# Reordering the last two experts of the MoE pipeline so that the final hidden product precedes the previous expert's output product, on all engines

A Trainium2 kernel in raw Bass, reviewed for correctness before it was run.

## The reference

~~~python
import jax, jax.numpy as jnp
from jax import lax
import numpy as np
D_MODEL = 1024
BATCH = 1
SEQ = 256
DEPTH = 1
DEC_BATCH = 1
DEC_SEQ = 256
PAST_LEN = 128
GRID_W = 64
NA_HEADS = 8
NA_HEAD_DIM = 64
NA_WIDTH = NA_HEADS * NA_HEAD_DIM
NA_ROWS = 8
NA_COLS = 16
NA_KEY_COLS = 2 * NA_COLS
SG_WIDTH = 512
SG_GROUPS = 4
SG_GROUP_DIM = SG_WIDTH // SG_GROUPS
SG_CHUNK = 128
CV_WIDTH = 512
CV_KERNEL = 31
IN_WIDTH = 3 * NA_WIDTH + 2 * SG_WIDTH + 2 * CV_WIDTH
SPLIT_POINTS = (NA_WIDTH, 2 * NA_WIDTH, 3 * NA_WIDTH, 3 * NA_WIDTH + SG_WIDTH,
                3 * NA_WIDTH + 2 * SG_WIDTH, 3 * NA_WIDTH + 2 * SG_WIDTH + CV_WIDTH)
N_BRANCH = 3
N_EXPERTS = 16
N_GROUPS = 4
EXPERTS_PER_GROUP = N_EXPERTS // N_GROUPS
TOP_K = 2
EXPERT_FF = 512
ALPHA = (2 * DEPTH) ** 0.25
BETA = (8 * DEPTH) ** -0.25
LN_EPS = 1e-5
NEG_INF = -1e30
kernel_name = "hybrid_na_sgmlp_conv_moe_encoder"
def layer_norm(x, g, b):
    xf = x.astype(jnp.float32)
    mu = jnp.mean(xf, axis=-1, keepdims=True)
    var = jnp.mean(jnp.square(xf - mu), axis=-1, keepdims=True)
    y = (xf - mu) * lax.rsqrt(var + LN_EPS) * g.astype(jnp.float32) + b.astype(jnp.float32)
    return y.astype(x.dtype)
def neighbourhood_attention(q, k, v, rpb):
    B, L, H, Dh = q.shape
    rows = L // GRID_W
    wr = min(NA_ROWS, rows)
    n_cb = GRID_W // NA_COLS
    r = np.arange(rows)
    key_rows = np.clip(r - wr // 2, 0, rows - wr)[:, None] + np.arange(wr)
    q_cols = np.arange(GRID_W).reshape(n_cb, NA_COLS)
    key_cols = (np.clip(q_cols[:, 0] - NA_COLS // 2, 0, GRID_W - NA_KEY_COLS)[:, None]
                + np.arange(NA_KEY_COLS))
    col_start = np.clip(q_cols - NA_COLS // 2, 0, GRID_W - NA_COLS)
    kc = key_cols[:, None, :]
    col_valid = (kc >= col_start[:, :, None]) & (kc < col_start[:, :, None] + NA_COLS)
    row_off = key_rows - r[:, None] + NA_ROWS - 1
    col_off = np.clip(kc - q_cols[:, :, None] + NA_COLS - 1, 0, 2 * NA_COLS - 2)
    bias = rpb.astype(jnp.float32)[:, row_off[:, None, None, :, None], col_off[None, :, :, None, :]]
    qg = q.reshape(B, rows, n_cb, NA_COLS, H, Dh)
    kg = k.reshape(B, rows, GRID_W, H, Dh)[:, key_rows[:, None, :, None], key_cols[None, :, None, :]]
    vg = v.reshape(B, rows, GRID_W, H, Dh)[:, key_rows[:, None, :, None], key_cols[None, :, None, :]]
    s = jnp.einsum('brjqhd,brjwkhd->bhrjqwk', qg * (Dh ** -0.5), kg).astype(jnp.float32) + bias
    s = jnp.where(col_valid[:, :, None, :], s, NEG_INF)
    p = jax.nn.softmax(s, axis=(-2, -1)).astype(v.dtype)
    o = jnp.einsum('bhrjqwk,brjwkhd->brjqhd', p, vg)
    return o.reshape(B, L, H * Dh)
def token_mixer(x, w_in, b_in, w_gate, b_gate, rpb, w_a_o, sg_ln_g, sg_ln_b, w_s, b_s, w_b_o,
                conv_w, conv_b, cv_ln_g, cv_ln_b, w_c_o, w_o, b_o):
    B, L, D = x.shape
    z = x @ w_in + b_in
    q, k, v, u_sg, v_sg, glu_a, glu_g = jnp.split(z, SPLIT_POINTS, axis=-1)
    hd = (B, L, NA_HEADS, NA_HEAD_DIM)
    a = neighbourhood_attention(q.reshape(hd), k.reshape(hd), v.reshape(hd), rpb) @ w_a_o
    u = jax.nn.gelu(u_sg)
    vs = layer_norm(jax.nn.gelu(v_sg), sg_ln_g, sg_ln_b)
    vs = vs.reshape(B, L // SG_CHUNK, SG_CHUNK, SG_GROUPS, SG_GROUP_DIM)
    sv = jnp.einsum('gts,bnsgc->bntgc', w_s, vs) + b_s.T[:, :, None]
    bb = (u * sv.reshape(B, L, SG_WIDTH)) @ w_b_o
    h = glu_a * jax.nn.sigmoid(glu_g)
    h = lax.conv_general_dilated(h, conv_w[:, None, :], window_strides=(1,), padding='SAME',
                                 dimension_numbers=('NWC', 'WIO', 'NWC'),
                                 feature_group_count=CV_WIDTH) + conv_b
    c = jax.nn.silu(layer_norm(h, cv_ln_g, cv_ln_b)) @ w_c_o
    g = jax.nn.sigmoid((x @ w_gate + b_gate).astype(jnp.float32)).astype(x.dtype)
    g = g.reshape(B, L, N_BRANCH, D)
    merged = g[:, :, 0] * a + g[:, :, 1] * bb + g[:, :, 2] * c
    return merged @ w_o + b_o
def grouped_moe(x, w_router, b_router, w_e1, w_e3, w_e2):
    B, L, D = x.shape
    xt = x.reshape(B * L, D)
    s = jax.nn.sigmoid((xt @ w_router).astype(jnp.float32))
    sb = (s + b_router.astype(jnp.float32)).reshape(-1, N_GROUPS, EXPERTS_PER_GROUP)
    group_score = lax.top_k(sb, TOP_K)[0].sum(-1)
    gmask = jnp.argmax(group_score, axis=-1)[:, None] == jnp.arange(N_GROUPS)
    masked = jnp.where(gmask[:, :, None], sb, -jnp.inf).reshape(-1, N_EXPERTS)
    _, idx = lax.top_k(masked, TOP_K)
    w = jnp.take_along_axis(s, idx, axis=-1)
    w = w / jnp.sum(w, axis=-1, keepdims=True)
    gates = jnp.sum(jax.nn.one_hot(idx, N_EXPERTS, dtype=jnp.float32) * w[..., None], axis=1).astype(x.dtype)
    y = jnp.zeros_like(xt)
    for e in range(N_EXPERTS):
        h = jax.nn.silu(xt @ w_e1[e]) * (xt @ w_e3[e])
        y = y + gates[:, e:e + 1] * (h @ w_e2[e])
    return y.reshape(B, L, D)
def run_trunk(x, emb_ln_g, emb_ln_b, w_in, b_in, w_gate, b_gate, rpb, w_a_o, sg_ln_g, sg_ln_b,
              w_s, b_s, w_b_o, conv_w, conv_b, cv_ln_g, cv_ln_b, w_c_o, w_o, b_o, ln1_g, ln1_b,
              w_router, b_router, w_e1, w_e3, w_e2, ln2_g, ln2_b):
    x = layer_norm(x, emb_ln_g, emb_ln_b)
    for l in range(DEPTH):
        m = token_mixer(x, w_in[l], b_in[l], w_gate[l], b_gate[l], rpb[l], w_a_o[l], sg_ln_g[l], sg_ln_b[l],
                        w_s[l], b_s[l], w_b_o[l], conv_w[l], conv_b[l], cv_ln_g[l], cv_ln_b[l], w_c_o[l],
                        w_o[l], b_o[l])
        x = layer_norm(ALPHA * x + m, ln1_g[l], ln1_b[l])
        f = grouped_moe(x, w_router, b_router, w_e1[l], w_e3[l], w_e2[l])
        x = layer_norm(ALPHA * x + f, ln2_g[l], ln2_b[l])
    return x
def setup_inputs(seed: int = 0) -> dict:
    key = jax.random.key(seed)
    ks = iter(jax.random.split(key, 40))
    def nrm(shape, scale):
        return jax.random.normal(next(ks), shape, jnp.float32) * scale
    D = D_MODEL
    x_prompt = nrm((BATCH, SEQ, D), 1.0)
    x_sample = nrm((DEC_BATCH, DEC_SEQ, D), 1.0)
    emb_ln_g = 1.0 + nrm((D,), 0.02)
    emb_ln_b = nrm((D,), 0.02)
    col_scale = jnp.concatenate([jnp.ones((2 * NA_WIDTH,), jnp.float32),
                                 jnp.full((NA_WIDTH,), BETA, jnp.float32),
                                 jnp.ones((2 * SG_WIDTH + 2 * CV_WIDTH,), jnp.float32)])
    w_in = nrm((DEPTH, D, IN_WIDTH), D ** -0.5) * col_scale
    b_in = nrm((DEPTH, IN_WIDTH), 0.02)
    w_gate = nrm((DEPTH, D, N_BRANCH * D), D ** -0.5)
    b_gate = nrm((DEPTH, N_BRANCH * D), 0.02)
    rpb = nrm((DEPTH, NA_HEADS, 2 * NA_ROWS - 1, 2 * NA_COLS - 1), 0.1)
    w_a_o = nrm((DEPTH, NA_WIDTH, D), NA_WIDTH ** -0.5)
    sg_ln_g = 1.0 + nrm((DEPTH, SG_WIDTH), 0.02)
    sg_ln_b = nrm((DEPTH, SG_WIDTH), 0.02)
    w_s = nrm((DEPTH, SG_GROUPS, SG_CHUNK, SG_CHUNK), 0.5 * SG_CHUNK ** -0.5)
    b_s = 1.0 + nrm((DEPTH, SG_GROUPS, SG_CHUNK), 0.01)
    w_b_o = nrm((DEPTH, SG_WIDTH, D), SG_WIDTH ** -0.5)
    conv_w = nrm((DEPTH, CV_KERNEL, CV_WIDTH), CV_KERNEL ** -0.5)
    conv_b = nrm((DEPTH, CV_WIDTH), 0.02)
    cv_ln_g = 1.0 + nrm((DEPTH, CV_WIDTH), 0.02)
    cv_ln_b = nrm((DEPTH, CV_WIDTH), 0.02)
    w_c_o = nrm((DEPTH, CV_WIDTH, D), CV_WIDTH ** -0.5)
    w_o = nrm((DEPTH, D, D), BETA * D ** -0.5)
    b_o = nrm((DEPTH, D), 0.02)
    ln1_g = 1.0 + nrm((DEPTH, D), 0.02)
    ln1_b = nrm((DEPTH, D), 0.02)
    w_router = nrm((D, N_EXPERTS), D ** -0.5)
    b_router = nrm((N_EXPERTS,), 0.01)
    w_e1 = nrm((DEPTH, N_EXPERTS, D, EXPERT_FF), D ** -0.5)
    w_e3 = nrm((DEPTH, N_EXPERTS, D, EXPERT_FF), D ** -0.5)
    w_e2 = nrm((DEPTH, N_EXPERTS, EXPERT_FF, D), BETA * EXPERT_FF ** -0.5)
    ln2_g = 1.0 + nrm((DEPTH, D), 0.02)
    ln2_b = nrm((DEPTH, D), 0.02)
    return {"x_prompt": x_prompt, "x_sample": x_sample, "emb_ln_g": emb_ln_g, "emb_ln_b": emb_ln_b,
            "w_in": w_in, "b_in": b_in, "w_gate": w_gate, "b_gate": b_gate, "rpb": rpb, "w_a_o": w_a_o,
            "sg_ln_g": sg_ln_g, "sg_ln_b": sg_ln_b, "w_s": w_s, "b_s": b_s, "w_b_o": w_b_o,
            "conv_w": conv_w, "conv_b": conv_b, "cv_ln_g": cv_ln_g, "cv_ln_b": cv_ln_b, "w_c_o": w_c_o,
            "w_o": w_o, "b_o": b_o, "ln1_g": ln1_g, "ln1_b": ln1_b, "w_router": w_router,
            "b_router": b_router, "w_e1": w_e1, "w_e3": w_e3, "w_e2": w_e2, "ln2_g": ln2_g, "ln2_b": ln2_b}
def reference(x_prompt, x_sample, emb_ln_g, emb_ln_b, w_in, b_in, w_gate, b_gate, rpb, w_a_o,
              sg_ln_g, sg_ln_b, w_s, b_s, w_b_o, conv_w, conv_b, cv_ln_g, cv_ln_b, w_c_o, w_o, b_o,
              ln1_g, ln1_b, w_router, b_router, w_e1, w_e3, w_e2, ln2_g, ln2_b):
    weights = (emb_ln_g, emb_ln_b, w_in, b_in, w_gate, b_gate, rpb, w_a_o, sg_ln_g, sg_ln_b,
               w_s, b_s, w_b_o, conv_w, conv_b, cv_ln_g, cv_ln_b, w_c_o, w_o, b_o, ln1_g, ln1_b,
               w_router, b_router, w_e1, w_e3, w_e2, ln2_g, ln2_b)
    y_prompt = run_trunk(x_prompt, *weights)
    y_sample = run_trunk(x_sample, *weights)
    return (y_prompt, y_sample)
_drawn_inputs = setup_inputs
def setup_inputs(seed=0):
    import zlib
    import numpy as np
    out = dict(_drawn_inputs(seed))
    spreads = {}
    factors = {'b_gate': 4.28,
     'rpb': 3.386,
     'sg_ln_g': 8.0,
     'sg_ln_b': 6.225,
     'b_s': 4.319,
     'cv_ln_g': 3.726,
     'cv_ln_b': 3.226,
     'ln2_g': 2.932,
     'ln2_b': 2.769}
    for name, (base, spread) in spreads.items():
        noise = np.random.default_rng([zlib.crc32(name.encode()), seed]).standard_normal(out[name].shape)
        drawn = base * np.exp(spread * noise) if base else spread * noise
        out[name] = __import__('jax').numpy.asarray(drawn.astype(out[name].dtype))
    for name, factor in factors.items():
        out[name] = (out[name] * factor).astype(out[name].dtype)
    return out
~~~

## The kernel before

This version passed the check below.

Parts that the change does not touch are left out, as marked.

~~~python
from contextlib import ExitStack
import concourse.bass as bass
from concourse import mybir
P = 128
F32 = mybir.dt.float32
F32R = mybir.dt.float32r
I32 = mybir.dt.int32
ALU = mybir.AluOpType
ACT = mybir.ActivationFunctionType
AX = mybir.AxisListType
D = 1024
DC = D // P
T = 512
TT = T // P
SEQ = 256
W = 512
WC = W // P
GRID = 64
ROWS = SEQ // GRID
QCOLS = 16
KCOLS = 32
WINDOW = (0, 8, 24, 32)
PATTERN = (0, 1, 1, 2)
SHIFT = (0, -8, -16)
TAPS = 31
HALO = TAPS // 2
EXPERTS = 16
SLOTS = 128
FF = 512
ALPHA = 2.0 ** 0.25
EPS = 1e-5
QSCALE = 64 ** -0.5
RAW = 6
MORE = 6
RING = RAW + 3 * MORE
SPLIT = 3
M_SPLIT = 4
M_AHEAD = M_SPLIT - 1
UNIT = 1024
C_IDENT, C_BEFORE, C_IOTA, C_ONES = 0, 128, 256, 384
C_TOKEN = 512
C_HIGHER = 516
C_MASK = 532
C_ALL = C_MASK + 3 * KCOLS
V_IN, V_GATE, V_CONVB, V_CVG, V_CVB, V_EMBG, V_EMBB = 0, 28, 52, 56, 60, 64, 72
V_LN1G, V_LN1B, V_ALL = 80, 88, 96
U_GLU, U_V, U_VSG, U_QK, U_USG = 0, 8, 12, 16, 24
U_MERGE = 28
U_LAST = U_MERGE + 24
U_WO = U_LAST + 12
R_CONV = 2
U_MOE = U_WO + 8
U_OVER = U_MOE + 12 * EXPERTS
class Banks:
# ... lines 55 to 58 left out
    def loop(self, times, units, uses):
        used, full = list(self.used), list(self.full)
        for name, bank, unit in uses:
            self.at[name] = [bank, used[bank], full[bank], unit, units]
            used[bank] += 1
            full[bank] += unit is None
        for name, bank, _ in uses:
            self.at[name] += [used[bank] - self.used[bank], full[bank] - self.full[bank]]
        self.used = [a + (b - a) * times for a, b in zip(self.used, used)]
        self.full = [a + (b - a) * times for a, b in zip(self.full, full)]
def plan_banks():
# ... lines 70 to 107 left out
    for n in range(2):
        for t in range(TT):
            b.use(("mixed", n, t), 4 * n + t, U_WO + 4 * n + 3 if n == 0 or t == TT - 1 else None)
    b.use("router_bias", 3)
    for t in range(TT):
# ... lines 113 to 116 left out
    return b
M_H1, M_H3, M_Y, M_XT, M_HT, M_INFO = 0, 1, 2, 4, 6, 7
def encoder_layer(nc, A, out_prompt, out_sample):
    banks = plan_banks()
    ctx = ExitStack()
    m_used, m_full = list(banks.used), list(banks.full)
    def sem(name):
        return ctx.enter_context(nc.semaphore(name))
    x0_dram = nc.dram_tensor("x0_scratch", (T, D), F32).ap()
    v_dram = nc.dram_tensor("v_scratch", (T, W), F32).ap()
    rpb_dram = nc.dram_tensor("rpb_scratch", (QCOLS, A["rpb"].shape[1] * A["rpb"].shape[2] * A["rpb"].shape[3]),
                              F32).ap()
    x1_dram = nc.dram_tensor("x1_scratch", (T, D), F32).ap()
    y_dram = nc.dram_tensor("y_scratch", (2 * T, D), F32).ap()
    def sb(stack, name, shape, dt=F32):
        return stack.enter_context(nc.sbuf_tensor(name, [P] + shape, dt))
# ... lines 133 to 247 left out
    slot_none = sb(moe, "slot_none", [1])
    slot_info = sb(moe, "slot_info", [2, 2])
    slot_kept = sb(moe, "slot_kept", [2, 2])
    w_hi_more = sb(moe, "w_hi_more", [M_SPLIT - SPLIT, UNIT], F32R)
    w_lo_more = sb(moe, "w_lo_more", [M_SPLIT - SPLIT, UNIT], F32R)
    xg = sb(moe, "xg", [2, D])
    xgT_hi = sb(moe, "xgT_hi", [2, DC, SLOTS], F32R)
    xgT_lo = sb(moe, "xgT_lo", [2, DC, SLOTS], F32R)
    h_silu = sb(moe, "h_silu", [FF])
    h = sb(moe, "h", [FF])
    hT_hi = sb(moe, "hT_hi", [4, SLOTS], F32R)
    hT_lo = sb(moe, "hT_lo", [4, SLOTS], F32R)
    y = sb(moe, "y", [2, D])
    raw_late = sb(moe, "raw_late", [MORE, UNIT])
    psum = [ctx.enter_context(nc.psum_tensor(f"bank{b}", [P, 512], F32)) for b in range(8)]
# ... lines 263 to 317 left out
    scaled = sem("scaled")
    x1_ready = [sem(f"x1_ready{t}") for t in range(TT)]
    x1_stored = sem("x1_stored")
    router_scaled = sem("router_scaled")
    selected = sem("selected")
    routed = sem("routed")
    flag_ready = sem("flag_ready")
    onehot_ready = sem("onehot_ready")
    token_ready = sem("token_ready")
    rows_ready = sem("rows_ready")
    gathered = [sem(f"gathered{q}") for q in range(2)]
    xg_hi = sem("xg_hi")
    hT_hi_done = sem("hT_hi_done")
    y_stored = [sem(f"y_stored{q}") for q in range(2)]
    all_stored = sem("all_stored")
    lower_stored = sem("lower_stored")
    first_loaded = [sem(f"first_loaded{t}") for t in range(TT)]
    second_loaded = [sem(f"second_loaded{t}") for t in range(TT)]
    y_summed = sem("y_summed")
    final_step = sem("final_step")
    last_centred = sem("last_centred")
    out_ready = sem("out_ready")
    out_stored = sem("out_stored")
    def nth(j, per=0, i=None):
        return j if i is None or not per else i * per + j
    def bank(name):
        return psum[banks.at[name][0]]
    def filled(name, i=None):
        b, _, full, unit, units, _, more = banks.at[name]
        if unit is None:
            return psum_full[b], nth(full + 1, more, i)
        return unit_used, nth(unit + 1, units, i)
    def empty(name, i=None):
        b, used, _, _, _, more, _ = banks.at[name]
        return psum_free[b], nth(used, more, i)
    def drained(name, i=None):
        b, used, _, _, _, more, _ = banks.at[name]
        return psum_free[b], nth(used + 1, more, i)
    def frees(name):
        return psum_free[banks.at[name][0]]
    def fills(name):
        return psum_full[banks.at[name][0]]
    def ring_slot(j):
        return (j - U_MOE) % RING if j < U_OVER else (j - U_OVER) % (RING // 2)
    def raw_slot(j):
        if j < U_MOE:
            return raw[:, j % RAW, :]
        s = ring_slot(j)
        return (raw_more, raw, raw_late, raw_rows)[s // MORE][:, s % MORE, :]
    def raw_there(j, per=0, i=None):
# ... lines 368 to 370 left out
        before = U_MOE // RAW if s // MORE == 1 else 0
        if j < U_OVER:
            turn, ring = (j - U_MOE) // RING, RING
        else:
            turn, ring = (U_OVER - U_MOE) // RING + (j - U_OVER) // (RING // 2), RING // 2
        at = s % MORE if s // MORE == 1 else RAW + (s if s < MORE else s - RAW)
        return raw_loaded[at], nth(16 * (before + turn + 1), 16 * per // ring, i)
# ... lines 378 to 419 left out
    def _(sp):
        def load(j, source, n, per=0, i=None):
            if RAW <= j < U_MOE:
                sp.wait_ge(lo_cast, nth(j - RAW + 1, per, i))
            if U_MOE + MORE <= j < U_MOE + 2 * MORE or j >= U_OVER:
                sp.wait_ge(lo_cast, nth(j - RAW - MORE + 1, per, i))
            elif j >= U_MOE + RING:
# ... lines 427 to 437 left out
        for t in range(TT):
            x = (A["x_prompt"], A["x_sample"])[t // 2][0]
            sp.dma_start(x_in[:, t, :], x[tokens_of(t % 2), :]).then_inc(x_loaded[t], 16)
        copy, heads, table_row = rpb_dram.shape[1], A["rpb"].shape[2] * A["rpb"].shape[3], A["rpb"].shape[3]
        def load_bias(h2, hp, qr):
            for pat, j in ((0, 0), (1, 1), (2, 3)):
                at = (2 * hp + h2) * heads + (7 - qr) * table_row + 15 + SHIFT[pat]
                source = bass.AP(tensor=rpb_dram.tensor, offset=rpb_dram.offset + at,
                                 ap=[[copy - 1, QCOLS], [table_row, ROWS], [1, KCOLS]])
                rows = slice(64 * h2 + QCOLS * qr, 64 * h2 + QCOLS * (qr + 1))
                sp.dma_start(bias[rows, hp, j, :].rearrange("p (r c) -> p r c", r=ROWS), source).then_inc(
# ... lines 449 to 486 left out
        for n in range(2):
            for k in range(4):
                load(U_WO + 4 * n + k, w_o[:, 2 * k:2 * k + 2, n * 512:(n + 1) * 512], 512)
        def load_expert(kind, j, e, per=0, i=None):
            for k in range(4):
                if kind == 2:
                    source = w_e2[:, e, 2 * (k % 2):2 * (k % 2) + 2, (k // 2) * 512:(k // 2 + 1) * 512]
                else:
                    source = (w_e1 if kind == 1 else w_e3)[:, e, 2 * k:2 * k + 2, :]
                if i is not None:
                    source = source.rearrange("p e c n -> p (e c) n")
                load(j + k, source, 512, per, i)
        load_expert(1, U_MOE, 0)
        load_expert(3, U_MOE + 4, 0)
        load_expert(1, U_MOE + 8, 1)
        load_expert(2, U_MOE + 12, 0)
        load_expert(3, U_MOE + 16, 1)
        load_expert(1, U_MOE + 20, 2)
        with sp.Fori(0, 6) as i:
            for q in range(2):
                j = U_MOE + 24 + 12 * q
                load_expert(2, j, bass.ds(i * 2 + (q + 1), 1), 24, i)
                load_expert(3, j + 4, bass.ds(i * 2 + (q + 2), 1), 24, i)
                load_expert(1, j + 8, bass.ds(i * 2 + (q + 3), 1), 24, i)
        j = U_MOE + 24 + 12 * 12
        load_expert(2, j, 13)
        load_expert(3, j + 4, 14)
        load_expert(1, j + 8, 15)
        load_expert(2, j + 12, 14)
        load_expert(3, j + 16, 15)
        load_expert(2, j + 20, 15)
        def load_first():
            for t in range(TT):
                sp.dma_start(y_first[:, t, :], y_dram[tokens_of(t), :]).then_inc(first_loaded[t], 16)
        sp.wait_ge(flag_ready, 1)
        with sp.register("over_sp") as reg:
            sp.reg_load(reg, overflow[0:1, 0:1])
            with sp.If(sp.snap(reg) > 0):
                with sp.Fori(0, EXPERTS) as e:
                    for b in range(3):
                        j = U_OVER + 12 * b
                        load_expert(1, j, bass.ds(e, 1), 36, e)
                        load_expert(3, j + 4, bass.ds(e, 1), 36, e)
                        load_expert(2, j + 8, bass.ds(e, 1), 36, e)
                sp.wait_ge(all_stored, 1)
                load_first()
            with sp.Else():
                sp.wait_ge(lower_stored, 1)
                load_first()
        sp.wait_ge(all_stored, 1)
        for t in range(TT):
            sp.dma_start(y_second[:, t, :], y_dram[T + t * P:T + (t + 1) * P, :]).then_inc(second_loaded[t], 16)
        for t in range(TT):
# ... lines 540 to 544 left out
    def _(act):
# ... lines 546 to 554 left out
        def cast_hi(j, per=0, i=None):
# ... lines 556 to 560 left out
            elif j >= SPLIT:
                act.wait_ge(unit_used, nth(j - SPLIT + 1, per, i))
            act.copy(hi_slot(j), raw_slot(j)).then_inc(hi_cast, 1)
        for t in range(TT):
            act.wait_ge(rstd_ready, t + 1)
# ... lines 566 to 568 left out
        for c in range(DC + 1):
# ... lines 570 to 575 left out
            if c % 2:
                act.wait_ge(x0T_full, c)
                act.copy(xT_hi[:, c - 1, :], conv[:, (c - 1) % WC, :]).then_inc(x0T_hi_act, 1)
            if c == 1:
                cast_hi(1)
# ... lines 581 to 605 left out
        def copy_probsT(g):
            act.wait_ge(*filled(("probsT", g)))
            if g:
                act.wait_ge(*filled(("attended", g - 1)))
            act.copy(probsT[:], bank(("probsT", g))[:]).then_inc(frees(("probsT", g)), 1)
        def split_attended(g):
            act.wait_ge(*filled(("attended", g)))
            for h2 in range(2):
                rows = slice(64 * h2, 64 * h2 + 64)
                o = act.copy(attended_in(branch_hi[0], g, rows), attended_out(g, h2, rows))
            o.then_inc(attn_hi, 1)
        def gated_chunk_hi(c):
            act.wait_ge(gated, c + 1)
            act.copy(branch_hi[1][:, c, :], tmp[:, c % 2, :]).then_inc(gated_hi, 1)
        for u in range(U_MERGE + 1):
            if u < U_MERGE:
# ... lines 622 to 628 left out
            if u > U_USG:
                gated_chunk_hi(u - U_USG - 1)
            if u < U_V and u % 2:
                glu(u // 2)
            if U_QK <= u < U_USG:
# ... lines 634 to 648 left out
        def open_gate(r, n, d):
            if n < 2 and r:
                act.wait_ge(*drained(("branch", r - 1, n, d)))
            elif n == 2 and r < 2:
                act.wait_ge(*drained(("branch", 3, r, d)))
            elif n == 2:
# ... lines 655 to 659 left out
        def merged_hi_rows(r):
            for c in (2 * r, 2 * r + 1):
                act.wait_ge(merged_ready, c + 1)
                act.copy(mT_hi[:, c, :], merged[:, c, :]).then_inc(merged_hi, 1)
        for r in range(4):
            for n in range(2):
# ... lines 666 to 668 left out
                cast_hi(u + 3)
                if r == R_CONV + 1 and n == 0:
                    for c in range(WC):
                        act.wait_ge(conv_scaled, c + 1)
# ... lines 673 to 675 left out
                cast_hi(u + 4)
                if r == R_CONV + 1 and n == 0:
                    for c in range(WC):
                        act.wait_ge(conv_silu, c + 1)
                        act.copy(branch_hi[2][:, c, :], conv[:, c, :]).then_inc(conv_hi, 1)
                if r == R_CONV and n == 0:
                    for c in range(WC):
                        act.wait_ge(centred, c + 1)
                        act.activation(squares[c], conv[:, c, :], ACT.Square).then_inc(squared, 1)
                if r == R_CONV and n == 1:
                    act.wait_ge(*drained("conv_var"))
                    act.activation(conv_rstd, conv_vare, ACT.Sqrt).then_inc(conv_root, 1)
# ... lines 688 to 708 left out
        def copy_x1T(t):
            for half in range(2):
                name = ("x1T", t, half)
                act.wait_ge(*filled(name))
                act.copy(x1T[:, 4 * half:4 * half + 4, tokens_of(t)],
                         bank(name)[:].rearrange("p (c n) -> p c n", c=4)).then_inc(frees(name), 1)
        normalise(0)
        normalise(1)
        copy_x1T(0)
        normalise(2)
        copy_x1T(1)
        normalise(3)
        cast_hi(U_MOE)
        copy_x1T(2)
        cast_hi(U_MOE + 1)
        copy_x1T(3)
        act.wait_ge(*filled("router"))
        act.activation(r_s[:].rearrange("p t g e -> p (t g e)"), bank("router")[:, 0:TT * EXPERTS],
                       ACT.Sigmoid).then_inc(frees("router"), 1)
        cast_hi(U_MOE + 2)
        cast_hi(U_MOE + 3)
        def split_xg(n, q):
            for half in range(2):
                act.wait_ge(*m_filled(M_XT + half, n))
                act.copy(xgT_hi[:, q, 4 * half:4 * half + 4, :],
                         psum[M_XT + half][:].rearrange("p (c n) -> p c n", c=4)).then_inc(xg_hi, 1)
        def silu(unit, n, h_before=None):
            act.wait_ge(unit_used, unit + 1)
            if h_before is not None:
                act.wait_ge(*m_drained(M_H3, h_before))
            act.activation(h_silu[:], psum[M_H1][:], ACT.Silu).then_inc(psum_free[M_H1], 1)
        def split_hT(n):
            act.wait_ge(*m_filled(M_HT, n))
            act.copy(hT_hi[:].rearrange("p c n -> p (c n)"), psum[M_HT][:]).then_inc(hT_hi_done, 1)
        def scale_y(unit, n, q, half):
            act.wait_ge(unit_used, unit + 1)
            act.wait_ge(rows_ready, n + 1)
            act.activation(y[:, q, half * 512:(half + 1) * 512], psum[M_Y + half][:], ACT.Copy,
                           scale=slot_gate[:, q:q + 1]).then_inc(psum_free[M_Y + half], 1)
        def expert(n, q, j, per=0, i=None):
            for k in range(12):
                if j + k + M_AHEAD < U_OVER:
                    cast_hi(j + k + M_AHEAD, per, i)
                if k == 1:
                    split_xg(n + 1, 1 - q)
                if k == 5:
                    split_hT(n)
                if k == 7:
                    silu(nth(j + 7, per, i), n + 1, n)
                if k == 9:
                    scale_y(nth(j + 9, per, i), n, q, 0)
                if k == 11:
                    scale_y(nth(j + 11, per, i), n, q, 1)
        split_xg(0, 0)
        for u in range(U_MOE + TT, U_MOE + 4 + M_AHEAD):
            cast_hi(u)
        silu(U_MOE + 3, 0)
        with act.Fori(0, 7) as i:
            for q in range(2):
                expert(i * 2 + q, q, U_MOE + 4 + 12 * q, 24, i)
        expert(14, 0, U_MOE + 4 + 12 * 14)
        j = U_MOE + 4 + 12 * 15
        for k in range(8):
            if j + k + M_AHEAD < U_OVER:
                cast_hi(j + k + M_AHEAD)
            if k == 3:
                split_hT(15)
            if k == 5:
                scale_y(j + 5, 15, 1, 0)
            if k == 7:
                scale_y(j + 7, 15, 1, 1)
        act.wait_ge(flag_ready, 1)
        with act.register("over_act") as reg:
            act.reg_load(reg, overflow[0:1, 0:1])
            with act.If(act.snap(reg) > 0):
                with act.Fori(0, EXPERTS) as e:
                    for b in range(3):
                        n, j = e * 3 + (EXPERTS + b), U_OVER + 12 * b
                        split_xg(n, 0)
                        for k in range(4):
                            cast_hi(j + k, 36, e)
                        silu(nth(j + 3, 36, e), n)
                        for k in range(4, 8):
                            cast_hi(j + k, 36, e)
                        split_hT(n)
                        for k in range(8, 12):
                            cast_hi(j + k, 36, e)
                            if k % 2:
                                scale_y(nth(j + k, 36, e), n, 0, (k - 8) // 2)
                act.nop()
            with act.Else():
                act.nop()
        for t in range(TT - 2):
            act.wait_ge(rstd_ready, 10 + t)
# ... lines 803 to 805 left out
    def _(dve):
        steps = [0, 0, None]
        def step(k=1):
            steps[0] += k
            return steps[0] if steps[2] is None else steps[2] * steps[1] + steps[0]
        def cast_lo(j, per=0, i=None):
            dve.wait_ge(hi_cast, nth(j, per, i))
            dve.tensor_tensor(lo_slot(j), raw_slot(j), hi_slot(j).bitcast(F32),
# ... lines 814 to 838 left out
        for c in range(DC):
# ... lines 840 to 847 left out
            if c == 1:
                cast_lo(1)
        dve.wait_ge(*drained("vectors"))
        last = {0: 0, 1: 0}
        conv_steps = WC * (TAPS + 1)
        def convolve(start, end):
            for n in range(start, min(end, conv_steps)):
# ... lines 855 to 870 left out
                else:
                    dve.wait_ge(dve_step, last[k % 2])
                    sum_ = odd if k % 2 else even
                    o = dve.scalar_tensor_tensor(out=sum_, in0=shifted, scalar=conv_col[:, k, c:c + 1], in1=sum_,
                                                 op0=ALU.mult, op1=ALU.add)
                o.then_inc(dve_step, 1)
                last[k % 2] = step()
        def glu(c):
            dve.wait_ge(*filled(("glu_a", c)))
# ... lines 880 to 919 left out
        for u in range(U_MERGE + 1):
            if u < U_MERGE:
                cast_lo(u + 2)
            if 19 <= u < 27:
                divide_probs(u - 19)
            if 21 <= u < 29:
                split_attended(u - 21)
            if u > U_USG:
                gated_chunk_lo(u - U_USG - 1)
            if u < U_V and u % 2:
                glu(u // 2)
            if u == 1:
# ... lines 932 to 1032 left out
        for r in range(4):
            for n in range(2):
                u = U_MERGE + 6 * r + 3 * n
                cast_lo(u + 2)
                convolve(done, done + 4)
                done += 4
                if r == R_CONV and n == 0:
                    dve.wait_ge(conv_ready, WC)
                    sum_chunks([conv[:, c, :] for c in range(WC)])
                if r == R_CONV and n == 1:
                    dve.wait_ge(squared, WC)
                    sum_chunks(squares)
                if r == R_CONV + 1 and n == 0:
                    scale_conv()
                cast_lo(u + 3)
                convolve(done, done + 4)
                done += 4
                cast_lo(u + 4)
                if r == R_CONV:
                    variance() if n else centre()
                if r == R_CONV + 1 and n == 0:
                    for c in range(WC):
                        dve.wait_ge(conv_hi, c + 1)
# ... lines 1056 to 1062 left out
        for r in range(4):
            u = U_LAST + 3 * r
            cast_lo(u + 2)
            if r == 0:
                dve.wait_ge(dve_step, step(0))
            cast_lo(u + 3)
            if r:
                merged_lo_rows(r - 1)
            cast_lo(u + 4)
            weigh(r, 2)
        merged_lo_rows(3)
# ... lines 1074 to 1086 left out
        for u in range(U_WO + 2, U_MOE):
            cast_lo(u)
            if u == U_WO + 4:
                dve.wait_ge(x0_reloaded, 16 * TT)
# ... lines 1091 to 1137 left out
        dve.wait_ge(router_scaled, 4)
        cast_lo(U_MOE)
        by_expert = [TT, EXPERTS]
        tokens = token.unsqueeze(2).to_broadcast([P] + by_expert)
# ... lines 1142 to 1147 left out
        dve.tensor_copy(info[..., 0], tokens).then_inc(dve_step, 1)
        cast_lo(U_MOE + 1)
        dve.wait_ge(dve_step, step(6))
        dve.wait_ge(*drained("router"))
# ... lines 1152 to 1189 left out
        def make_onehot(e, q, b=0):
            slot = position[:, :, e if isinstance(e, int) else bass.ds(e, 1)]
            slot = slot.unsqueeze(2) if isinstance(e, int) else slot
            dve.scalar_tensor_tensor(out=onehot[:, q], in0=slot.to_broadcast([P, TT, SLOTS]), scalar=float(b * SLOTS),
                                     in1=iota_one[:].unsqueeze(1).to_broadcast([P, TT, SLOTS]),
                                     op0=ALU.subtract, op1=ALU.is_equal).then_inc(onehot_ready, 1)
        def slot_tokens(n, q, gathers, lists=None, keep=True):
            dve.wait_ge(*m_filled(M_INFO, n))
            if gathers is not None:
                dve.wait_ge(gathered[q], gathers * 16)
            if lists is not None:
                dve.wait_ge(rows_ready, lists)
            if keep:
                dve.tensor_copy(slot_kept[:, q, :], slot_info[:, q, :]).then_inc(dve_step, 1)
                dve.wait_ge(dve_step, step())
            dve.tensor_scalar(slot_none[:], psum[M_INFO][:, 1:2], 0.0, 65536.0, ALU.is_equal, ALU.mult).then_inc(
                dve_step, 1)
            dve.wait_ge(dve_step, step())
            dve.tensor_tensor(slot_token[:, q:q + 1], slot_none[:], psum[M_INFO][:, 0:1], ALU.add).then_inc(
                token_ready, 1)
            dve.scalar_tensor_tensor(out=slot_info[:, q, 0:1], in0=slot_none[:], scalar=-1.0,
                                     in1=psum[M_INFO][:, 1:2], op0=ALU.add, op1=ALU.add)
            dve.tensor_reduce(slot_info[:, q, 1:2], psum[M_INFO][:, 2:4], AX.X, ALU.add).then_inc(
                psum_free[M_INFO], 1)
        def slot_rows(n, q, scatters, source):
            dve.wait_ge(*m_drained(M_INFO, n))
            if scatters is not None:
                dve.wait_ge(y_stored[q], scatters * 16)
            dve.tensor_copy(slot_row[:, q:q + 1], source[:, q, 0:1])
            dve.tensor_copy(slot_gate[:, q:q + 1], source[:, q, 1:2]).then_inc(rows_ready, 1)
        def split_xg(n, q):
            for half in range(2):
                dve.wait_ge(xg_hi, n * 2 + (half + 1))
                part_of = (slice(None), q, slice(4 * half, 4 * half + 4))
                dve.tensor_tensor(xgT_lo[part_of], psum[M_XT + half][:].rearrange("p (c n) -> p c n", c=4),
                                  xgT_hi[part_of].bitcast(F32), ALU.subtract).then_inc(psum_free[M_XT + half], 1)
        def gate_h(unit, n):
            dve.wait_ge(unit_used, unit + 1)
            dve.wait_ge(*m_drained(M_H1, n))
            dve.tensor_tensor(h[:], h_silu[:], psum[M_H3][:], ALU.mult).then_inc(psum_free[M_H3], 1)
        def split_hT(n):
            dve.wait_ge(hT_hi_done, n + 1)
            dve.tensor_tensor(hT_lo[:].rearrange("p c n -> p (c n)"), psum[M_HT][:],
                              hT_hi[:].rearrange("p c n -> p (c n)").bitcast(F32),
                              ALU.subtract).then_inc(psum_free[M_HT], 1)
        make_onehot(0, 0)
        dve.wait_ge(dve_step, step())
        make_onehot(1, 1)
        slot_tokens(0, 0, None, keep=False)
        dve.tensor_reduce(most[:], bank("position")[:, 64:80], AX.X, ALU.max).then_inc(frees("position"), 1)
        slot_tokens(1, 1, None, keep=False)
        dve.wait_ge(*drained("position"))
        dve.tensor_scalar(overflow[:], most[:], float(SLOTS), None, ALU.is_gt).then_inc(flag_ready, 1)
        cast_lo(U_MOE + 2)
        cast_lo(U_MOE + 3)
        make_onehot(2, 0)
        split_xg(0, 0)
        for u in range(U_MOE + TT, U_MOE + 4 + M_AHEAD):
            cast_lo(u)
        slot_tokens(2, 0, 1)
        def expert(n, q, j, scatters, more=True, per=0, i=None):
            last = isinstance(n, int) and n == EXPERTS - 1
            for k in range(8 if last else 12):
                if j + k + M_AHEAD < U_OVER:
                    cast_lo(j + k + M_AHEAD, per, i)
                if k == 1 and not last:
                    split_xg(n + 1, 1 - q)
                if k == 3:
                    gate_h(nth(j + 3, per, i), n)
                    if last:
                        split_hT(n)
                if k == 5 and not last:
                    split_hT(n)
                if k == 7 and more:
                    make_onehot(n + 3, 1 - q)
                if k == (3 if last else 7):
                    kept = i is not None or n < EXPERTS - 2
                    slot_rows(n, q, scatters, slot_kept if kept else slot_info)
                if k == 10 and more:
                    slot_tokens(n + 3, 1 - q, nth(q + 1, 1, i) if i is not None else (n + 3) // 2,
                                None if scatters is None else n)
        expert(0, 0, U_MOE + 4, None)
        expert(1, 1, U_MOE + 16, None)
        with dve.Fori(0, 5) as i:
            base = steps[0]
            steps[1:] = 4, i
            for q in range(2):
                expert(i * 2 + (2 + q), q, U_MOE + 4 + 12 * q, i + 1, True, 24, i + 1)
            assert steps[0] - base == 4
        steps[:] = base + 20, 0, None
        for n in range(12, EXPERTS):
            expert(n, n % 2, U_MOE + 4 + 12 * n, n // 2, n == 12)
        with dve.register("over_dve") as reg:
            dve.reg_load(reg, overflow[0:1, 0:1])
            with dve.If(dve.snap(reg) > 0):
                with dve.Fori(0, EXPERTS) as e:
                    base = steps[0]
                    steps[1:] = 3, e
                    for b in range(3):
                        n, j = e * 3 + (EXPERTS + b), U_OVER + 12 * b
                        make_onehot(e, 0, b + 1)
                        slot_tokens(n, 0, e * 3 + (EXPERTS // 2 + b), n, False)
                        slot_rows(n, 0, e * 3 + (EXPERTS // 2 + b), slot_info)
                        split_xg(n, 0)
                        for k in range(8):
                            cast_lo(j + k, 36, e)
                        gate_h(nth(j + 7, 36, e), n)
                        split_hT(n)
                        for k in range(8, 12):
                            cast_lo(j + k, 36, e)
                    assert steps[0] - base == 3
                dve.nop()
            with dve.Else():
                dve.nop()
        for t in range(TT):
            dve.wait_ge(first_loaded[t], 16)
# ... lines 1306 to 1432 left out
    def _(pe):
# ... lines 1434 to 1445 left out
        def features(j, outs, x_hi, x_lo, per=0, i=None):
# ... lines 1447 to 1455 left out
            o.then_inc(unit_used, 1)
        def tokens(j, k, last, outs, x_hi, x_lo, choose, per=0, i=None):
            pe.wait_ge(lo_cast, nth(j + 1, per, i))
            hi, lo = unit_of(hi_slot(j), 512), unit_of(lo_slot(j), 512)
            for t, out in enumerate(outs):
                for c in range(2):
                    o = three(out, choose(x_hi[:, 2 * k + c, :], t), choose(x_lo[:, 2 * k + c, :], t), hi[:, c, :],
                              lo[:, c, :], k == 0 and c == 0, last and c == 1)
            o.then_inc(unit_used, 1)
        def scores(g):
# ... lines 1466 to 1571 left out
        def merge(u, r, n):
            for d in range(2):
                features(u + d, [("gate", r, n, d)], xT_hi, xT_lo)
            if r == R_CONV and n < 2:
                conv_var() if n else conv_mean()
            if n == 0:
# ... lines 1578 to 1595 left out
        def mix_out(t):
            name = ("mixed", 1, t)
            for k in range(1, 4):
# ... lines 1599 to 1601 left out
                for c in range(2):
                    o = three(bank(name)[:], in_row(mT_hi[:, 2 * k + c, :], t), in_row(mT_lo[:, 2 * k + c, :], t),
                              hi[:, c, :], lo[:, c, :], False, k == 3 and c == 1)
            if t < TT - 1:
                o.then_inc(fills(name), 1)
# ... lines 1607 to 1653 left out
        def slots(n, e, q):
            pe.wait_ge(onehot_ready, n + 1)
            pe.wait_ge(*m_empty(M_INFO, n))
            for t in range(TT):
                row = info[:, t, e, :] if isinstance(e, int) else info[:, t, bass.ds(e, 1), :].rearrange(
                    "p e k -> p (e k)")
                o = pe.matmul(psum[M_INFO][:, 0:4], onehot[:, q, t, :], row, start=t == 0, stop=t == TT - 1)
            o.then_inc(psum_full[M_INFO], 1)
        def turn_xg(n, q, gathers):
            pe.wait_ge(gathered[q], gathers * 16 + 16)
            for half in range(2):
                pe.wait_ge(*m_empty(M_XT + half, n))
                for k in range(4):
                    c = 4 * half + k
                    o = pe.transpose(psum[M_XT + half][:, k * P:(k + 1) * P], xg[:, q, c * P:(c + 1) * P], ident)
                o.then_inc(psum_full[M_XT + half], 1)
        def hidden(b, n, q, j, k, per=0, i=None):
            if k == 0:
                pe.wait_ge(*m_empty(b, n))
                for half in range(2):
                    pe.wait_ge(*m_drained(M_XT + half, n))
            tokens(j, k, k == 3, [psum[b][:]], xgT_hi[:, q], xgT_lo[:, q], lambda x, t: x, per, i)
        def turn_h(n):
            pe.wait_ge(*m_empty(M_HT, n))
            pe.wait_ge(*m_drained(M_H3, n))
            for k in range(4):
                o = pe.transpose(psum[M_HT][:, k * P:(k + 1) * P], h[:, k * P:(k + 1) * P], ident)
            o.then_inc(psum_full[M_HT], 1)
        def output(n, j, k, per=0, i=None):
            if k == 0:
                pe.wait_ge(*m_drained(M_HT, n))
            if k % 2 == 0:
                pe.wait_ge(*m_empty(M_Y + k // 2, n))
            tokens(j, k % 2, k % 2 == 1, [psum[M_Y + k // 2][:]], hT_hi, hT_lo, lambda x, t: x, per, i)
        pe.wait_ge(routed, 1)
        slots(0, 0, 0)
        slots(1, 1, 1)
        turn_xg(0, 0, 0)
        for k in range(4):
            hidden(M_H1, 0, 0, U_MOE + k, k)
        slots(2, 2, 0)
        def expert(n, q, j, gathers, more=True, per=0, i=None):
            for k in range(4):
                hidden(M_H3, n, q, j + k, k, per, i)
                if k == 1:
                    turn_xg(n + 1, 1 - q, gathers)
            for k in range(4):
                hidden(M_H1, n + 1, 1 - q, j + 4 + k, k, per, i)
                if k == 1:
                    turn_h(n)
            for k in range(4):
                output(n, j + 8 + k, k, per, i)
                if k == 1 and more:
                    slots(n + 3, n + 3, 1 - q)
        with pe.Fori(0, 6) as i:
            for q in range(2):
                expert(i * 2 + q, q, U_MOE + 4 + 12 * q, i + q, True, 24, i)
        for n in (12, 13, 14):
            expert(n, n % 2, U_MOE + 4 + 12 * n, (n + 1) // 2, n == 12)
        j = U_MOE + 4 + 12 * 15
        for k in range(4):
            hidden(M_H3, 15, 1, j + k, k)
        turn_h(15)
        for k in range(4):
            output(15, j + 4 + k, k)
        pe.wait_ge(flag_ready, 1)
        with pe.register("over_pe") as reg:
            pe.reg_load(reg, overflow[0:1, 0:1])
            with pe.If(pe.snap(reg) > 0):
                with pe.Fori(0, EXPERTS) as e:
                    for b in range(3):
                        n, j = e * 3 + (EXPERTS + b), U_OVER + 12 * b
                        slots(n, e, 0)
                        turn_xg(n, 0, e * 3 + (EXPERTS // 2 + b))
                        for k in range(4):
                            hidden(M_H1, n, 0, j + k, k, 36, e)
                        for k in range(4):
                            hidden(M_H3, n, 0, j + 4 + k, k, 36, e)
                        turn_h(n)
                        for k in range(4):
                            output(n, j + 8 + k, k, 36, e)
                pe.nop()
            with pe.Else():
                pe.nop()
    moe.close()
    ctx.close()
_INS = ["x_prompt", "x_sample", "emb_ln_g", "emb_ln_b", "w_in", "b_in", "w_gate", "b_gate", "rpb", "w_a_o",
        "sg_ln_g", "sg_ln_b", "w_s", "b_s", "w_b_o", "conv_w", "conv_b", "cv_ln_g", "cv_ln_b", "w_c_o", "w_o", "b_o",
# ... lines 1742 to 1759 left out
def kernel(**inputs):
# ... lines 1761 to 1766 left out
    for name in _INS + ["consts"]:
        a = constants() if name == "consts" else _np.ascontiguousarray(inputs[name])
        arrays[f"in_{name}_dram"] = a
        args[name] = nc.dram_tensor(f"in_{name}_dram", a.shape, _mybir.dt.from_np(a.dtype), kind="ExternalInput").ap()
    outs = [nc.dram_tensor(f"out_{i}_dram", (1, SEQ, D), F32, kind="ExternalOutput").ap() for i in range(2)]
# ... lines 1772 to 1775 left out
~~~

## The change

The change shortens the tail of the expert pipeline. The up-projection of expert 15 is computed before the down-projection of expert 14, so that gating, transposing and splitting expert 15's hidden rows overlap with expert 14's output product. Weight loads are reordered to match, and experts 14 and 15 become one explicit schedule of 20 units on the engines. Expert 15's transposed hidden rows go into the part of `xgT_hi`/`xgT_lo` that expert 14 no longer needs, so `hT_hi`/`hT_lo` stay free for expert 14.

~~~diff
--- before.py
+++ after.py
@@ -337,8 +337,9 @@
     final_step = sem("final_step")
     last_centred = sem("last_centred")
     out_ready = sem("out_ready")
     out_stored = sem("out_stored")
+    last_hT_hi, last_hT_lo = xgT_hi[:, 0, 0:4, :], xgT_lo[:, 0, 0:4, :]
     def nth(j, per=0, i=None):
         return j if i is None or not per else i * per + j
     def bank(name):
         return psum[banks.at[name][0]]
@@ -511,10 +512,10 @@
         j = U_MOE + 24 + 12 * 12
         load_expert(2, j, 13)
         load_expert(3, j + 4, 14)
         load_expert(1, j + 8, 15)
-        load_expert(2, j + 12, 14)
-        load_expert(3, j + 16, 15)
+        load_expert(3, j + 12, 15)
+        load_expert(2, j + 16, 14)
         load_expert(2, j + 20, 15)
         def load_first():
             for t in range(TT):
                 sp.dma_start(y_first[:, t, :], y_dram[tokens_of(t), :]).then_inc(first_loaded[t], 16)
@@ -736,11 +737,11 @@
             act.wait_ge(unit_used, unit + 1)
             if h_before is not None:
                 act.wait_ge(*m_drained(M_H3, h_before))
             act.activation(h_silu[:], psum[M_H1][:], ACT.Silu).then_inc(psum_free[M_H1], 1)
-        def split_hT(n):
+        def split_hT(n, hT_hi=hT_hi[:]):
             act.wait_ge(*m_filled(M_HT, n))
-            act.copy(hT_hi[:].rearrange("p c n -> p (c n)"), psum[M_HT][:]).then_inc(hT_hi_done, 1)
+            act.copy(hT_hi.rearrange("p c n -> p (c n)"), psum[M_HT][:]).then_inc(hT_hi_done, 1)
         def scale_y(unit, n, q, half):
             act.wait_ge(unit_used, unit + 1)
             act.wait_ge(rows_ready, n + 1)
             act.activation(y[:, q, half * 512:(half + 1) * 512], psum[M_Y + half][:], ACT.Copy,
@@ -765,19 +766,27 @@
         silu(U_MOE + 3, 0)
         with act.Fori(0, 7) as i:
             for q in range(2):
                 expert(i * 2 + q, q, U_MOE + 4 + 12 * q, 24, i)
-        expert(14, 0, U_MOE + 4 + 12 * 14)
-        j = U_MOE + 4 + 12 * 15
-        for k in range(8):
+        j = U_MOE + 4 + 12 * 14
+        for k in range(20):
             if j + k + M_AHEAD < U_OVER:
                 cast_hi(j + k + M_AHEAD)
-            if k == 3:
-                split_hT(15)
+            if k == 1:
+                split_xg(15, 1)
             if k == 5:
-                scale_y(j + 5, 15, 1, 0)
+                split_hT(14)
             if k == 7:
-                scale_y(j + 7, 15, 1, 1)
+                silu(j + 7, 15, 14)
+            if k == 13:
+                scale_y(j + 13, 14, 0, 0)
+                split_hT(15, last_hT_hi)
+            if k == 15:
+                scale_y(j + 15, 14, 0, 1)
+            if k == 17:
+                scale_y(j + 17, 15, 1, 0)
+            if k == 19:
+                scale_y(j + 19, 15, 1, 1)
         act.wait_ge(flag_ready, 1)
         with act.register("over_act") as reg:
             act.reg_load(reg, overflow[0:1, 0:1])
             with act.If(act.snap(reg) > 0):
@@ -1226,12 +1235,12 @@
         def gate_h(unit, n):
             dve.wait_ge(unit_used, unit + 1)
             dve.wait_ge(*m_drained(M_H1, n))
             dve.tensor_tensor(h[:], h_silu[:], psum[M_H3][:], ALU.mult).then_inc(psum_free[M_H3], 1)
-        def split_hT(n):
+        def split_hT(n, hT_hi=hT_hi[:], hT_lo=hT_lo[:]):
             dve.wait_ge(hT_hi_done, n + 1)
-            dve.tensor_tensor(hT_lo[:].rearrange("p c n -> p (c n)"), psum[M_HT][:],
-                              hT_hi[:].rearrange("p c n -> p (c n)").bitcast(F32),
+            dve.tensor_tensor(hT_lo.rearrange("p c n -> p (c n)"), psum[M_HT][:],
+                              hT_hi.rearrange("p c n -> p (c n)").bitcast(F32),
                               ALU.subtract).then_inc(psum_free[M_HT], 1)
         make_onehot(0, 0)
         dve.wait_ge(dve_step, step())
         make_onehot(1, 1)
@@ -1247,25 +1256,21 @@
         for u in range(U_MOE + TT, U_MOE + 4 + M_AHEAD):
             cast_lo(u)
         slot_tokens(2, 0, 1)
         def expert(n, q, j, scatters, more=True, per=0, i=None):
-            last = isinstance(n, int) and n == EXPERTS - 1
-            for k in range(8 if last else 12):
+            for k in range(12):
                 if j + k + M_AHEAD < U_OVER:
                     cast_lo(j + k + M_AHEAD, per, i)
-                if k == 1 and not last:
+                if k == 1:
                     split_xg(n + 1, 1 - q)
                 if k == 3:
                     gate_h(nth(j + 3, per, i), n)
-                    if last:
-                        split_hT(n)
-                if k == 5 and not last:
+                if k == 5:
                     split_hT(n)
                 if k == 7 and more:
                     make_onehot(n + 3, 1 - q)
-                if k == (3 if last else 7):
-                    kept = i is not None or n < EXPERTS - 2
-                    slot_rows(n, q, scatters, slot_kept if kept else slot_info)
+                if k == 7:
+                    slot_rows(n, q, scatters, slot_kept)
                 if k == 10 and more:
                     slot_tokens(n + 3, 1 - q, nth(q + 1, 1, i) if i is not None else (n + 3) // 2,
                                 None if scatters is None else n)
         expert(0, 0, U_MOE + 4, None)
@@ -1276,10 +1281,27 @@
             for q in range(2):
                 expert(i * 2 + (2 + q), q, U_MOE + 4 + 12 * q, i + 1, True, 24, i + 1)
             assert steps[0] - base == 4
         steps[:] = base + 20, 0, None
-        for n in range(12, EXPERTS):
+        for n in (12, 13):
             expert(n, n % 2, U_MOE + 4 + 12 * n, n // 2, n == 12)
+        j = U_MOE + 4 + 12 * 14
+        for k in range(16):
+            if j + k + M_AHEAD < U_OVER:
+                cast_lo(j + k + M_AHEAD)
+            if k == 1:
+                split_xg(15, 1)
+            if k == 3:
+                gate_h(j + 3, 14)
+            if k == 5:
+                split_hT(14)
+            if k == 7:
+                slot_rows(14, 0, 7, slot_info)
+            if k == 11:
+                gate_h(j + 11, 15)
+            if k == 13:
+                split_hT(15, last_hT_hi, last_hT_lo)
+                slot_rows(15, 1, 7, slot_info)
         with dve.register("over_dve") as reg:
             dve.reg_load(reg, overflow[0:1, 0:1])
             with dve.If(dve.snap(reg) > 0):
                 with dve.Fori(0, EXPERTS) as e:
@@ -1678,9 +1700,9 @@
             pe.wait_ge(*m_drained(M_H3, n))
             for k in range(4):
                 o = pe.transpose(psum[M_HT][:, k * P:(k + 1) * P], h[:, k * P:(k + 1) * P], ident)
             o.then_inc(psum_full[M_HT], 1)
-        def output(n, j, k, per=0, i=None):
+        def output(n, j, k, per=0, i=None, hT_hi=hT_hi, hT_lo=hT_lo):
             if k == 0:
                 pe.wait_ge(*m_drained(M_HT, n))
             if k % 2 == 0:
                 pe.wait_ge(*m_empty(M_Y + k // 2, n))
@@ -1707,16 +1729,27 @@
                     slots(n + 3, n + 3, 1 - q)
         with pe.Fori(0, 6) as i:
             for q in range(2):
                 expert(i * 2 + q, q, U_MOE + 4 + 12 * q, i + q, True, 24, i)
-        for n in (12, 13, 14):
+        for n in (12, 13):
             expert(n, n % 2, U_MOE + 4 + 12 * n, (n + 1) // 2, n == 12)
-        j = U_MOE + 4 + 12 * 15
+        j = U_MOE + 4 + 12 * 14
         for k in range(4):
-            hidden(M_H3, 15, 1, j + k, k)
-        turn_h(15)
+            hidden(M_H3, 14, 0, j + k, k)
+            if k == 1:
+                turn_xg(15, 1, 7)
         for k in range(4):
-            output(15, j + 4 + k, k)
+            hidden(M_H1, 15, 1, j + 4 + k, k)
+            if k == 1:
+                turn_h(14)
+        for k in range(4):
+            hidden(M_H3, 15, 1, j + 8 + k, k)
+        for k in range(4):
+            output(14, j + 12 + k, k)
+            if k == 1:
+                turn_h(15)
+        for k in range(4):
+            output(15, j + 16 + k, k, 0, None, last_hT_hi, last_hT_lo)
         pe.wait_ge(flag_ready, 1)
         with pe.register("over_pe") as reg:
             pe.reg_load(reg, overflow[0:1, 0:1])
             with pe.If(pe.snap(reg) > 0):
~~~

## The check

The check is the build for the chip, then a run in the instruction-level simulator with its race detector on. The run must end, and the outputs must be finite and agree with the reference within bounds. The ways it can end:

A. it passes
B. a data race: two accesses to the same memory (SBUF, PSUM or DRAM) that nothing orders, a PSUM bank conflict among them
C. a semaphore race: a wait that different increments can meet, or an increment or clear that is not ordered with a wait and can change what the wait sees
D. deadlock or hang: instructions wait on each other for ever, whether the build finds the cycle, the simulator stops, or the run times out
E. NaN or inf turns up in an output or on the way
F. wrong values: finite, but they differ from the reference by more than the check allows
G. a read of memory that was never written or still holds another tile's data, or an access out of bounds
H. the build refuses the kernel: no space, an operand or instruction that the hardware rules do not allow, or a check of the builder such as low-precision accumulation
I. the chip stops the program with an error

## The review, before the run

Write j = U_MOE + 172 for the first unit of the new tail. U_OVER = U_MOE + 12·16 = j + 20, so the tail holds units j to j+19.

**Load order.** SP now loads w3(15) at U_MOE+180 and w2(14) at U_MOE+184; w2(15) stays at U_MOE+188. PE uses w3(14) at j, w1(15) at j+4, w3(15) at j+8, w2(14) at j+12 and w2(15) at j+16. These agree.

**`last_hT_hi`/`last_hT_lo` over `xgT[0]`.** The last readers of expert 14's `xgT[0]` are the `hidden(M_H3, 14, ...)` units j to j+3. ACT writes only after `m_filled(M_HT, 15)`, which comes from `turn_h(15)` later in PE order. DVE writes after `hT_hi_done` reaches 16. In the overflow branch, `split_xg(16, 0)` waits for `turn_xg`, which follows `output(15)` on PE. Safe. The shape [P, 4, 128] is contiguous and the dtype is still F32R.

**`h` and `h_silu`.** `gate_h(j + 11, 15)` waits for `unit_used` j+12, after `turn_h(14)` has read `h`. `silu(j + 7, 15, 14)` waits for M_H3 of expert 14 to drain. Safe.

**PSUM banks.**
- M_H3 for 15 waits for `gate_h(14)`.
- M_HT for 15 waits for `split_hT(14)`.
- M_Y for `output(15)` waits for `scale_y(14)`, which ACT issues at k = 13 and 15.

All are ordered.

**Slot rows.** Experts up to 13 use `slot_kept`; 14 and 15 use `slot_info`, as before. The scatter count is 7 for both. `rows_ready` reaches 15 at DVE k = 7 and 16 at k = 13, before the `scale_y` calls that need it.

**Cross waits around k = 13.** PE reaches `turn_h(15)` after unit j+13, whose low cast DVE made at k = 10. `gate_h(15)` is at k = 11. ACT's `split_hT(15, last_hT_hi)` then runs, and DVE's follows. There is no cycle here.

**Weight casts: the place that deserves the least trust.** M_AHEAD = M_SPLIT − 1 = 3, so step k casts unit j+k+3. Expert 13 ends with the cast of j+2, and the tail must cast j+3 to j+19, which is k = 0 to 16.
- ACT runs `for k in range(20)` under `if j + k + M_AHEAD < U_OVER`. It casts through k = 16, so unit j+19 gets its high part.
- DVE runs `for k in range(16)`. Its last trip is k = 15, which casts unit j+18. The guard would allow k = 16, but the loop has ended.
- No later line on the path makes up `cast_lo(j + 19)`. The old last expert ran 8 trips and needed k ≤ 4, so this did not arise.

`lo_cast` counts one per unit, as `load` shows by waiting for `j - RAW + 1`. DVE therefore leaves it at U_OVER − 1.

The last `output(15, j + 16 + k, k, ...)` calls `tokens` for unit j+19, where `pe.wait_ge(lo_cast, nth(j + 1, per, i))` asks for U_OVER. PE stops there.

`unit_used` then never reaches j+20, so ACT blocks in `scale_y(j + 19, 15, 1, 1)`. Expert 15's rows cannot be completed and stored, and SP waits on `all_stored`.

The overflow branch gives no rescue. Before any new `cast_lo`, DVE waits there in `slot_tokens` for M_INFO, which the stopped PE must fill.

**Numerics.** The arithmetic per expert is unchanged. The stuck wait also keeps PE from reading the uncast low slot, so wrong values are not the first symptom.

Chances: A 2%, B 2%, C 1%, D 92%, E 0.5%, F 1%, G 0.5%, H 0.5%, I 0.5%.
Forecast: D.

## The result

The version deadlocked.

~~~text
DeadlockException: Deadlock detected!
simulate(): machine quiescent with 17 timeline(s) still parked — deadlock:
  core 0 I-1640: parked on SemWait { wait: SyncWait { sync_type: semaphore, id: 138, ant_name: Some("unit_used"), wait_mode: sem_ge_imm, wait_value: Some(264), wait_reg: None }, receive_overhead_ns: 4 }
  core 0 I-3727: parked on SemWait { wait: SyncWait { sync_type: semaphore, id: 220, ant_name: Some("second_loaded0"), wait_mode: sem_ge_imm, wait_value: Some(16), wait_reg: None }, receive_overhead_ns: 11 }
  core 0 I-3957: parked on SemWait { wait: SyncWait { sync_type: semaphore, id: 150, ant_name: Some("psum_free3"), wait_mode: sem_ge_imm, wait_value: Some(36), wait_reg: None }, receive_overhead_ns: 8 }
  core 0 I-7206: parked on DeviceAcquire { device: Engine { engine: PE, component: WAIT_STAGE }, role: OTHER, parts: DeviceParts { mask: 65535, mode: 0 } }
  core 0 I-7206: parked on SemWait { wait: SyncWait { sync_type: semaphore, id: 137, ant_name: Some("lo_cast"), wait_mode: sem_ge_imm, wait_value: Some(264), wait_reg: None }, receive_overhead_ns: 29 }
  core 0 I-7207: parked on DeviceAcquire { device: Engine { engine: PE, component: WAIT_STAGE }, role: OTHER, parts: DeviceParts { mask: 65535, mode: 0 } }
  core 0 I-7208: parked on DeviceAcquire { device: Engine { engine: PE, component: WAIT_STAGE }, role: OTHER, parts: DeviceParts { mask: 65535, mode: 0 } }
  core 0 I-7209: parked on DeviceAcquire { device: Engine { engine: PE, component: WAIT_STAGE }, role: OTHER, parts: DeviceParts { mask: 65535, mode: 0 } }
  core 0 I-7210: parked on DeviceAcquire { device: Engine { engine: PE, component: WAIT_STAGE }, role: OTHER, parts: DeviceParts { mask: 65535, mode: 0 } }
  core 0 I-7211: parked on DeviceAcquire { device: Engine { engine: PE, component: WAIT_STAGE }, role: OTHER, parts: DeviceParts { mask: 65535, mode: 0 } }
  core 0 I-7213: parked on DeviceAcquire { device: Engine { engine: PE, component: WAIT_STAGE }, role: OTHER, parts: DeviceParts { mask: 65535, mode: 0 } }
  core 0 I-790: parked on SemWait { wait: SyncWait { sync_type: semaphore, id: 214, ant_name: Some("all_stored"), wait_mode: sem_ge_imm, wait_value: Some(1), wait_reg: None }, receive_overhead_ns: 0 }
  The program has branches, so an instruction said to be still to come may never run.
  Core 0: PE is stuck at I-7206 (Matmult, kernel.py:1465): lo_cast (Sem137) is 263 and must be >= 264. DVE I-3482 (TensorTensor, kernel.py:822) would have added 1, but DVE has gone past it and it hasn't run.
[cut]
~~~

## The repair

A later version passed the same check. Against the failing version:

~~~diff
--- before.py
+++ after.py
@@ -1279,19 +1279,19 @@
             base = steps[0]
             steps[1:] = 4, i
             for q in range(2):
                 expert(i * 2 + (2 + q), q, U_MOE + 4 + 12 * q, i + 1, True, 24, i + 1)
             assert steps[0] - base == 4
         steps[:] = base + 20, 0, None
         for n in (12, 13):
             expert(n, n % 2, U_MOE + 4 + 12 * n, n // 2, n == 12)
         j = U_MOE + 4 + 12 * 14
-        for k in range(16):
+        for k in range(17):
             if j + k + M_AHEAD < U_OVER:
                 cast_lo(j + k + M_AHEAD)
             if k == 1:
                 split_xg(15, 1)
             if k == 3:
                 gate_h(j + 3, 14)
             if k == 5:
                 split_hT(14)
             if k == 7:
~~~

## Why

**The fault.** The new tail on DVE makes one trip too few for its weight casts. Its header is `for k in range(16):`, and each trip casts the unit three ahead through `cast_lo(j + k + M_AHEAD)`.

The constants give the numbers. U_MERGE is 28, so U_LAST is 52, U_WO is 64, U_MOE is 72 and U_OVER is 72 + 12·16 = 264. In the tail, j = U_MOE + 4 + 12·14 = 244. With M_AHEAD = 3, trip k casts unit 247 + k. The guard `if j + k + M_AHEAD < U_OVER` admits k up to 16, which is unit 263. The loop ends at k = 15, which is unit 262.

`lo_cast` rises by one per unit from unit 0, so it ends at 263. ACT's matching loop is `for k in range(20)`, so it has a trip k = 16 in which it casts the high part of unit 263.

**Order of events.** On PE the last unit is `output(15, j + 16 + k, k, ...)` at k = 3, which is unit 263. Its `tokens` call begins with `pe.wait_ge(lo_cast, nth(j + 1, per, i))`, a wait for 264. On DVE, the increment should stand after the cast of unit 262 at k = 15 and before `with dve.register("over_dve")`. Nothing stands there, so DVE leaves the loop and goes on. PE is therefore waiting for an increment that the path taken does not contain, not for one held behind another wait.

The tool says just this: "lo_cast (Sem137) is 263 and must be >= 264", and of a DVE instruction that would have added one, "DVE has gone past it and it hasn't run".

The other parked waits follow:
- `unit_used` at 264 fits ACT's `scale_y(j + 19, 15, 1, 1)`, which waits for unit 263 plus one.
- That same `scale_y` would increment `psum_free[M_Y + 1]`, which is bank 3. This fits the wait on `psum_free3`.
- `all_stored` fits SP's `sp.wait_ge(all_stored, 1)`. SP loads `y_second` only after it, which fits the wait on `second_loaded0`.

**The repair.** Its single changed line, `for k in range(17):`, adds trip k = 16. No `if k == ...` in the loop matches 16, so the trip performs only `cast_lo(263)`. That fills the low slot PE is about to read and brings `lo_cast` to 264. It cures the fault: the missing data is produced as well as the missing count. Lowering PE's wait would have let it read a low slot that does not hold unit 263.

The repaired version keeps the rest of the change and passes. The swapped loads on SP, `last_hT_hi` and `last_hT_lo` over `xgT`, the new parameters of `split_hT` and `output`, the PE order and ACT's 20 trips therefore have no part in the failure.

**Not settled.** The message is cut, and some code that waits on or raises `psum_free3`, `all_stored` and `second_loaded0` is left out, so those engines are matched by fit. The skipped DVE instruction most likely belongs to the overflow branch, since that branch holds the only later `cast_lo` printed. If so, this run did not take the branch, and no run above shows that branch with the new tail.

## On a chip

It would do harm on a chip: PE waits for `lo_cast` to reach 264, and no instruction on the path taken adds the last one, so the kernel would not finish. This rests on the code and on the Trainium skill's "Debugging Trainium Hangs", which names unsatisfiable semaphore waits as a cause of kernel hangs and describes the execution timeout that follows. No chip run is shown.

## The review in hindsight

The review named the fault and the right letter. The deciding step was to turn the look-ahead into a range of trips: "the tail must cast j+3 to j+19, which is k = 0 to 16". It then compared that range with each engine's loop header in turn, and found ACT's 20 trips enough and DVE's 16 one short.

It also closed the way out that could have hidden the fault, by looking for a later line that makes up `cast_lo(j + 19)`, the overflow branch included. Its remark on that branch describes what would happen if the branch were taken. The tool's note that DVE had gone past the remaining increment suggests that it was skipped. Either way PE receives no increment.

The predicted waits of PE on `lo_cast` at U_OVER, ACT on `unit_used` at the same number, and SP on `all_stored` match the printed list. It left the values symbolic. Putting in 263 and 264 would have given the tool's numbers exactly, but nothing in the argument depended on that.

## What to carry to other kernels

When a loop casts or loads a fixed distance ahead, its last trip must reach the last unit minus that distance, whatever the other work in the loop needs, unless later code on that engine does the rest; counted from zero, that is one trip more than the difference. A bound such as `< U_OVER` only stops the loop from going too far; it does not make it go far enough. When a tail is merged or reordered on several engines, compute the last trip each engine needs, and compare the final value of every counting semaphore with the largest wait on it.
